# A change to a kernel

A Trainium2 kernel in raw Bass. Each change is traced through the code before it is run; then its result is given, and at the end why.

## The inputs

From the reference program:

~~~python
D_MODEL = 1024
BATCH = 1
SEQ = 2048
DEPTH = 1
DEC_BATCH = 8
DEC_SEQ = 8
PAST_LEN = 8192
PAGE_SIZE = 128
N_HEADS = 8
N_KV_HEADS = 2
HEAD_DIM = 64
GQA_GROUP = N_HEADS // N_KV_HEADS
N_IDX_HEADS = 8
D_IDX = 64
TOPK_MAX = 256
HGRN_HEADS = 4
HGRN_DK = 128
HGRN_DV = 128
HGRN_CHUNK = 64
NUM_BUCKETS = 32
MAX_EXACT = 16
MAX_DISTANCE = 128
ATTN_WIDTH = N_HEADS * HEAD_DIM
HGRN_WIDTH = HGRN_HEADS * HGRN_DV
MIX_WIDTH = ATTN_WIDTH + HGRN_WIDTH
D_FF = 4 * D_MODEL
QUERY_BLOCK = 128
EPS = 1e-6
kernel_name = "hymba_dsa_hgrn2_sandwich_step"
_drawn_inputs = setup_inputs
def setup_inputs(seed: int = 0) -> dict:
    key = jax.random.key(seed)
    ks = jax.random.split(key, 24)
    n_pages = PAST_LEN // PAGE_SIZE
    used = DEC_BATCH * n_pages
    n_phys = used + max(1, used // 4)
    proj = sum(_split_sizes())
    def nrm(k, shape, scale=1.0):
        return jax.random.normal(k, shape, dtype=jnp.float32) * scale
    def gain(k, shape):
        return 1.0 + nrm(k, shape, 0.02)
    page_table = jax.random.permutation(ks[0], n_phys)[:used].reshape(DEC_BATCH, n_pages).astype(jnp.int32)
    return {
        "x_prompt": nrm(ks[1], (BATCH, SEQ, D_MODEL)),
        "x_sample": nrm(ks[2], (DEC_BATCH, DEC_SEQ, D_MODEL)),
        "cache_k": nrm(ks[3], (DEPTH, n_phys, PAGE_SIZE, N_KV_HEADS, HEAD_DIM)),
        "cache_v": nrm(ks[4], (DEPTH, n_phys, PAGE_SIZE, N_KV_HEADS, HEAD_DIM)),
        "cache_idx_k": nrm(ks[5], (DEPTH, n_phys, PAGE_SIZE, D_IDX)),
        "state_hgrn": nrm(ks[6], (DEPTH, DEC_BATCH, HGRN_HEADS, HGRN_DK, HGRN_DV), 0.5),
        "page_table": page_table,
        "rel_bias": nrm(ks[7], (NUM_BUCKETS, N_HEADS), 0.5),
        "hgrn_lb_logits": nrm(ks[8], (DEPTH + 1, HGRN_HEADS * HGRN_DK)),
        "norm_pre_mix": gain(ks[9], (DEPTH, D_MODEL)),
        "norm_post_mix": gain(ks[10], (DEPTH, D_MODEL)),
        "norm_pre_mlp": gain(ks[11], (DEPTH, D_MODEL)),
        "norm_post_mlp": gain(ks[12], (DEPTH, D_MODEL)),
        "w_in": nrm(ks[13], (DEPTH, D_MODEL, proj), D_MODEL ** -0.5),
        "w_out": nrm(ks[14], (DEPTH, MIX_WIDTH, D_MODEL), MIX_WIDTH ** -0.5),
        "hgrn_out_norm": gain(ks[15], (DEPTH, HGRN_WIDTH)),
        "w_up": nrm(ks[16], (DEPTH, D_MODEL, D_FF), D_MODEL ** -0.5),
        "w_down": nrm(ks[17], (DEPTH, D_FF, D_MODEL), D_FF ** -0.5),
    }
def setup_inputs(seed=0):
    import zlib
    import numpy as np
    out = dict(_drawn_inputs(seed))
    spreads = {}
    factors = {'norm_post_mix': 10.737,
     'norm_pre_mlp': 37.81,
     'norm_post_mlp': 61.421,
     'hgrn_out_norm': 10.901,
     'rel_bias': 3.639,
     'cache_k': 3.232}
    for name, (base, spread) in spreads.items():
        noise = np.random.default_rng([zlib.crc32(name.encode()), seed]).standard_normal(out[name].shape)
        drawn = base * np.exp(spread * noise) if base else spread * noise
        out[name] = __import__('jax').numpy.asarray(drawn.astype(out[name].dtype))
    for name, factor in factors.items():
        out[name] = (out[name] * factor).astype(out[name].dtype)
    return out
~~~

## The kernel

This version passes the check below. Parts that the changes do not touch are left out, as marked.

~~~python
import math
from contextlib import ExitStack
import numpy as np
import concourse.bass as bass
from concourse import mybir
F32 = mybir.dt.float32
F32R = mybir.dt.float32r
BF16 = mybir.dt.bfloat16
I32 = mybir.dt.int32
ALU = mybir.AluOpType
ACT = mybir.ActivationFunctionType
AX = mybir.AxisListType
D = 1024
T = 2048
NS, TS = 8, 8
TA = T + NS * TS
P = 128
KD = D // P
HEADS, KVH, DH = 8, 2, 64
GROUP = HEADS // KVH
IH, DI = 8, 64
RH, DK = 4, 128
# ... lines 23 to 28 left out
C_Q, C_K, C_V, C_QI, C_KI, C_WI, C_RQ, C_RF, C_RI, C_RG, PROJ = np.cumsum(
# ... lines 30 to 33 left out
SKEW = 3 * P
LEVELS = 7
LEAST_K = 1e-37
ST = 512
NST = T // ST
class Chain:
    def __init__(self, eng, sem, base=0):
        self.eng, self.sem, self.base, self.n = eng, sem, base, 0
# ... lines 42 to 45 left out
def memory(nc, ctx):
    def sb(name, shape, dt=F32):
        return ctx.enter_context(nc.sbuf_tensor(name, shape, dt))
    def ps(name, shape, dt=F32):
        return ctx.enter_context(nc.psum_tensor(name, shape, dt))
    def sem(name):
        return nc.alloc_semaphore(name)
    return sb, ps, sem
# ... lines 54 to 60 stand in the diff
    SR = NS * TS
    KINDS = ("kv", "rg", "rf", "q", "rq", "qi", "ri")
    BY_ROWS = ("kv", "rg", "ri")
    NK = len(KINDS)
    PER = 4 * NK
    ALL = PER * NST
    END = NST - 1
    with ExitStack() as ctx:
        sb, ps, sem = memory(nc, ctx)
# ... lines 70 to 72 left out
        aT, aT_s = sb("hT", [P, 2, 2, KD, ST], F32R), sb("hT_sample", [P, KD, 2, SR], F32R)
# ... lines 74 to 80 stand in the diff
        qst = sb("q_stage", [P, 4, ST])
# ... lines 82 to 86 left out
        kst, bst = sb("k_stage", [P, 2, ST]), sb("b_stage", [P, 2, ST])
        gst, exg = sb("g_stage", [P, 4, ST]), sb("exp_neg_g", [P, 4, ST])
# ... lines 89 to 96 left out
        ident_in, gain_in, const_rdy, fold_in = sem("a_ident"), sem("a_gain"), sem("a_const"), sem("a_fold")
        w_in = [sem(f"a_w{b}") for b in range(RAW)]
        x0_in = [sem(f"a_x0{t}") for t in range(4)]
        hi_rdy, lo_rdy, w_used, u_done = sem("a_whi"), sem("a_wlo"), sem("a_wused"), sem("a_u")
        x_rdy, xs_in = sem("a_x_rdy"), sem("a_xs")
        sq_done, rs_done, rs_in = sem("a_sq"), sem("a_rs"), sem("a_rsin")
        h_rdy, turned, h_hi, h_lo = sem("a_h"), sem("a_hTps"), sem("a_hThi"), sem("a_hTlo")
        sq_s, rs_s, rs_s_in, hs_rdy, turned_s, hs_hi, hs_lo = (sem(f"a_s_{n}") for n in ("sq", "rs", "rsin", "h", "ps", "hi", "lo"))
        kv_rdy, g_mul, exf_done, q_rdy, rq_rdy, qi_rdy, v_rdy = (sem(f"a_{n}") for n in ("kv", "gmul", "exf", "q", "rq", "qi", "v"))
# ... lines 106 to 111 stand in the diff
        chain, lb_exp, one_rdy = sem("a_chain"), sem("a_lbexp"), sem("a_one")
# ... lines 113 to 136 left out
        with nc.Block() as block:
            @block.sync
            def _(sp):
# ... lines 140 to 156 left out
                def out(dst, src, done):
                    sp.dma_start(dst, src).then_inc(done, 16)
# ... lines 159 to 163 left out
                def store(i, p):
                    tok = slice(i * ST, (i + 1) * ST)
# ... lines 166 to 177 left out
                    if 12 <= p < 20:
                        c = (p - 12) // 2
                        if p % 2 == 0:
                            sp.wait_ge(k_rdy, 4 * i + c + 1)
                            out(sc["rkT"][c, :, tok], kst[:, c % 2, :], k_out[c % 2])
# ... lines 183 to 188 stand in the diff
                            out(sc["qT" if p == 15 else "qiT"][c, :, tok], qst[:, c, :], q_out[c])
# ... lines 190 to 196 left out
                def store_sample(p):
                    own = slice(T, TA)
# ... lines 199 to 233 left out
                for e in range(ALL + 3):
# ... lines 235 to 237 left out
                    if e >= 3:
                        store(*divmod(e - 3, PER))
                        if (e - 3) // PER == END:
                            store_sample((e - 3) % PER)
# ... lines 242 to 248 stand in the diff
                    sp.wait_ge(b_out[b], 32 * NST)
# ... lines 250 to 252 left out
            def _(pool):
                pool.dma_start(xs[:, :], io["x_sample"].rearrange("b t (o d) -> (b t) o d", o=1)[:, 0, :]).then_inc(xs_in, 16)
                for i in range(1, NST):
                    pool.wait_ge(turned, KD * i)
# ... lines 257 to 262 stand in the diff
                def hi(g):
# ... lines 264 to 282 left out
                def turned_high(i, k, b):
                    act.wait_ge(turned, KD * i + k + 1)
                    act.activation(aT[:, i % 2, 0, k, :], acc[:, b, :], ACT.Copy, scale=gain[:, k:k + 1]).then_inc(h_hi, 1)
                def leave(i, kind, n):
# ... lines 287 to 294 stand in the diff
                            act.wait_ge(r_rdy, 4 * i - 3 + n)
# ... lines 296 to 313 left out
                def sample(p):
# ... lines 315 to 344 left out
                        act.activation(flat(qist_s[:, :, :]), turned_rows("qi"), ACT.Copy, scale=0.125).then_inc(qi_s_rdy, 1)
# ... lines 346 to 352 stand in the diff
                hi(1)
# ... lines 354 to 356 left out
                for i in range(NST):
                    for p in range(PER):
# ... lines 359 to 366 left out
                        if 12 <= p < 20 and p % 2:
                            c = (p - 13) // 2
                            act.wait_ge(f_rdy, 4 * i + c + 1)
                            act.wait_ge(k_out[c % 2], 16 * (2 * i + c // 2))
# ... lines 371 to 376 stand in the diff
                        if (i, p) == (0, 0):
# ... lines 378 to 399 left out
            def _(dve):
# ... lines 401 to 458 left out
                def decay(i, c):
# ... lines 460 to 465 stand in the diff
                    one_over(e)
# ... lines 467 to 471 left out
                def sample(p):
# ... lines 473 to 478 left out
                        dve.tensor_tensor(gst_s, acc[0:SR, bank_s("rg"), :], ghb[0:SR, :], ALU.mult).then_inc(g_mul_s, 1)
# ... lines 480 to 497 left out
                    if p == 25:
                        dve.wait_ge(g_mul_s, 1)
# ... lines 500 to 505 stand in the diff
# ... lines 506 to 566 left out
            def _(pe):
# ... lines 568 to 614 left out
                for i in range(NST):
                    h = aT[:, i % 2, :, :, :]
                    for p in range(PER):
# ... lines 618 to 668 left out
                        if i < END and p >= 19 and p < 27:
# ... lines 670 to 677 left out
# ... lines 678 to 697 stand in the diff
# ... lines 698 to 701 left out
        AT = sb("pair_weights", [P, 2, RH, P])
        S = sb("state", [P, RH, P])
        mx = sb("mix_rows", [P, 2, RH, P])
        junk = sb("squares", [P, P])
# ... lines 706 to 717 stand in the diff
        ms_rdy, rs_done, mix_rdy, done = sem("r_ms"), sem("r_rs"), sem("r_mixr"), sem("r_done")
# ... lines 719 to 727 stand in the diff
            for par in range(2):
                body(NCH - 2 + par, NCH // 2 - 1, par)
# ... lines 730 to 736 stand in the diff
# ... lines 737 to 739 left out
        with nc.Block() as block:
            @block.sync
            def _(sp):
                def turned(dst, src, g, par, done):
                    sp.dma_start(dst[:, par, :, :], sc[src][:, :, bass.ds(g * P, P)].rearrange("h p t -> p h t")).then_inc(done[par], 16)
# ... lines 745 to 750 stand in the diff
                    sp.dma_start(vt[:, par, :, :].rearrange("p h v -> p (h v)"),
                                 sc["ri"][bass.ds(g * P, P), :]).then_inc(qv_in[par], 16)
                def load_gate(g, par):
                    sp.dma_start(gt[:, par, :, :].rearrange("p h v -> p (h v)"),
                                 sc["rg"][bass.ds(g * P, P), :]).then_inc(gate_rdy[par], 16)
                def store(g, par):
                    sp.wait_ge(done, g + 1)
# ... lines 758 to 774 stand in the diff
                            sp.dma_start(ahead[dst].ap(), io[n]).then_inc(x_ld, 16)
                        sp.wait_ge(x_zero, 2)
# ... lines 777 to 812 left out
                sp.dma_start(io["state_prompt"].rearrange("o b h d v -> d (o b h) v"), S[:, :, :]).then_inc(st_out, 16)
# ... lines 814 to 828 stand in the diff
                        m = 1 << l
                        if not (isinstance(g, int) and g == 0 and n < 3):
# ... lines 831 to 833 left out
                        _, bs, ref = halves(flat(bt[:, par, :, :]), l)
# ... lines 835 to 841 stand in the diff
                act.preload_act_table_set("natural_log_exp_and_others")
                act.dma_start(ahead["pages"][:, :], io["pages_by_half"]).then_inc(x_pages, 16)
# ... lines 844 to 850 left out
                def roots(g):
                    act.wait_ge(ms_rdy, g + 1)
                    act.activation(st[:, 2, :], st[:, 1, :], ACT.Ln).then_inc(rs_done, 1)
                    act.wait_ge(rs_done, 3 * g + 1)
# ... lines 855 to 873 stand in the diff
# ... lines 874 to 877 left out
                    for n in range(1, LEVELS):
# ... lines 879 to 886 left out
# ... lines 887 to 894 stand in the diff
                        act.wait_ge(s_done, g)
# ... lines 896 to 922 stand in the diff
# ... lines 923 to 938 left out
                def mix(g, j, par):
# ... lines 940 to 943 left out
                    for h in range(RH):
                        dve.scalar_tensor_tensor(mx[:, par, h, :], pO[:, par, h * P:(h + 1) * P], st[:, 3, h:h + 1],
                                                 gt[:, par, h, :], ALU.mult, ALU.mult).then_inc(mix_rdy, 1)
# ... lines 947 to 958 stand in the diff
                    def pick(slot):
                        dve.wait_ge(lv_done, SLOTS * g + slot + 1)
                        dve.wait_ge(cp_done, SLOTS * g + slot)
# ... lines 962 to 973 stand in the diff
                    dve.wait_ge(eb_done, g + 1)
                    dve.wait_ge(qv_in[par], 32 * j + 32)
# ... lines 976 to 978 left out
                    for n in range(LEVELS):
                        dve.wait_ge(exp_done, LEVELS * g + n + 1)
# ... lines 981 to 995 stand in the diff
                    pick(SLOTS - 1)
# ... lines 997 to 1004 stand in the diff
# ... lines 1005 to 1007 left out
            def _(pe):
                def body(g, j, par):
                    pe.wait_ge(k_in[par], 16 * j + 16)
                    pe.wait_ge(qv_in[par], 32 * j + 32)
                    def bank_free(slot):
                        if not (isinstance(g, int) and g == 0 and slot < 4):
                            pe.wait_ge(cp_done, SLOTS * g + slot - 3)
                        return lv[:, (slot + 2 * par) % 4, :]
# ... lines 1016 to 1024 stand in the diff
                                mm = pe.matmul(o[r:r + m, s + m:s + 2 * m], X[:, ORDER[n], s:s + m], X[:, ORDER[n], s + m:s + 2 * m],
                                               start=True, stop=True, skip_group_check=True)
# ... lines 1027 to 1040 stand in the diff
                                kdt = pe.transpose(pT[:, h * P:(h + 1) * P], kd[:, h, :], ident[:, :])
# ... lines 1042 to 1061 left out
WIDTH = [(i + 1) * P for i in range(NT)]
# ... lines 1063 to 1072 left out
def search_columns(dt, at):
# ... lines 1074 to 1080 stand in the diff
        gidx = sb("gather_idx", [P, NS, 8], I32)
        gkv = sb("gather_kv", [P, NS, 4], I32)
        keep = {n: sb(n, [P, w], I32) for n, w in (("F", NSRCH), ("flip", NSRCH), ("F_s", 1), ("flip_s", 1))}
        with ExitStack() as place:
            at = memory(nc, place)[0]
            at("ahead_skip", [P, SOFF[NT] + NEWC + 2 * T + 4 * IH * P + NT * IH + 3 * P + 64])
            ahead = {n: at(n, shape, dt) for n, shape, dt in (
                ("identX", [P, P], F32), ("pages", [P, NS], I32), ("odd_half", [P, 2], F32), ("base", [P, 2, NS], I32),
                ("qi_blocks", [P, NS, P], F32), ("wi_rows", [P, NS], F32), ("same_query", [P, 2, TS], F32),
                ("wi_blocks", [P, NS, P], F32), ("ki_new", [P, NS, TS], F32), ("unseen", [P, TS], I32), ("ki_rows", [P, 4, ST], F32))}
        with ExitStack() as place:
            at = memory(nc, place)[0]
            at("probs_skip", [P, PROBS_SKIP // 4])
            probs = at("probs", [P, 2, GROUP, T])
            entry = {"near": probs[:, 1, 1, :].rearrange("p (h w) -> p h w", h=HEADS),
                     "q": probs[:, 1, 2, 0:HEADS * P].rearrange("p (h t) -> p h t", h=HEADS),
# ... lines 1097 to 1103 stand in the diff
                sb = memory(nc, sctx)[0]
                score_s = sb("scoreS", [P, NEWC])
                first = {n: sb(n, shape, dt) for n, shape, dt in (
                    ("kiT", [P, T], F32), ("ki_high", [P, T], F32R), ("qi_rows", [P, 2, IH, P], F32), ("qi_parts", [P, 2, IH, P], F32R),
                    ("wi", [P, NT, IH], F32), ("later", [P, P], I32), ("bits", [P, 32], I32), ("bits_negated", [P, 32], I32),
                    ("fold", [P, P], F32), ("fold_twice", [P, P], F32))}
                own_semaphores(nc, index_sample, io, sc, score_s, gidx, first, ahead)
                own_semaphores(nc, score_prompt_and_search_sample, io, sc, score, score_s, keep, first)
                own_semaphores(nc, mark_sample, io, score_s, bad_s, keep)
            own_semaphores(nc, attend_sample_and_search_prompt, io, sc, bad_s, gkv, score, keep)
            own_semaphores(nc, mark_prompt_and_recur_sample, io, sc, score, keep, entry)
        own_semaphores(nc, attend_prompt, io, sc, probs, entry)
def load_index_queries(eng, sc, qr, n, done):
    i, b = SEARCHED[n], n % 2
    for half in range(2):
        src = sc["qiT"][:, 64 * half:64 * half + 64, i * P:(i + 1) * P].rearrange("b p t -> p b t")
        for r in range(0, P, 64):
            eng.dma_start(qr[r:r + 64, b, half:IH:2, :], src).then_inc(done, 16)
def score_prompt_and_search_sample(nc, io, sc, score, score_s, keep, first):
    UNITS = [(i, c, w, h) for i in SEARCHED for c, w in ([(0, WIDTH[i])] if WIDTH[i] <= 2 * ST else [(0, 2 * ST), (2 * ST, WIDTH[i] - 2 * ST)])
# ... lines 1124 to 1126 left out
        sb, ps, sem = memory(nc, ctx)
# ... lines 1128 to 1131 left out
        later = first["later"]
        dots = ps("dots", [P, DB, 2 * ST])
        pc, bt = ps("folded_counts", [P, ST])[:, 0:1], ps("bias_turned", [P, ST])[:, 0:SKEW]
# ... lines 1135 to 1146 left out
        fold, fold2, biti, bitn = (first[n] for n in ("fold", "fold_twice", "bits", "bits_negated"))
# ... lines 1148 to 1278 left out
def mark_prompt_and_recur_sample(nc, io, sc, score, keep, entry):
    LV = 3
# ... lines 1281 to 1285 left out
        sb, ps, sem = memory(nc, ctx)
# ... lines 1287 to 1298 left out
        later = sb("laterC", [P, P], I32)
        const_rdy, chain, side_rdy, F_rdy, bad_rdy = (sem("b_" + n) for n in ("const", "chain", "side", "F", "bad"))
# ... lines 1301 to 1303 left out
        ident, lmask, ind = sb("identS", [P, P]), sb("level_masksS", [P, LEVELS + 1, P], I32), sb("seq_of", [NQ, NS])
        S0 = sb("states", [P, NS * RH, P])
        eb, qe, kd = (sb(n, [P, RH, NQ]) for n in ("s_exp_b", "s_q_exp_b", "s_kd"))
        X = sb("s_factors", [P, LV, RH * NQ])
        AT, kdn, Vm = sb("s_pairs", [NQ, RH, NQ]), sb("s_kd_rows", [NQ, RH, P]), sb("v_by_seq", [NQ, NS, RH * P])
# ... lines 1309 to 1313 left out
        pick, ns_mm, ns_add = sem("s_pick"), sem("s_nsmm"), sem("s_nsadd")
# ... lines 1315 to 1545 left out
        sb, ps, sem = memory(nc, ctx)
# ... lines 1547 to 1550 left out
        bias = sb("bias_parts", [P, 2, HEADS, 2 * P], F32R)
        near, V, k_first, ident, fold = (entry[n] for n in ("near", "v", "k", "ident", "fold"))
        ET = sb("probs_T", [P, 3, 2, ST], F32R)
        OT = sb("attn_T", [P, 2, ST])
        least = sb("least_so_far", [P, 2, 4])
# ... lines 1556 to 1562 left out
        k_rdy = sem("p_k")
# ... lines 1564 to 1577 left out
        chunks = [(u, c) for u, (i, h) in enumerate(UNITS) for c in range(0, WIDTH[i], ST)]
# ... lines 1579 to 1900 left out
        sb, ps, sem = memory(nc, ctx)
        ident, qb, wd, e2, W, kn, unseen, G = (ahead[n] for n in (
            "identX", "qi_blocks", "wi_rows", "same_query", "wi_blocks", "ki_new", "unseen", "ki_rows"))
# ... lines 1904 to 2068 left out
        sb, ps, sem = memory(nc, ctx)
# ... lines 2070 to 2072 left out
        before, own = sb("y_before", [P, NG, P]), sb("y_own", [P, 2, Y * P])
        total, upto, base, zero = (sb(n, [P, P]) for n in ("y_total", "y_upto", "y_base", "y_zero"))
        own_new = sb("y_own_new", [P, TS])
        side, t = sb("y_side", [P, NEWC], BF16), sb("y_t", [P, 2, Y * P], BF16)
        fold, back, backb = sb("y_fold", [P, P]), sb("y_back", [P, P]), sb("y_back_bf", [P, P], BF16)
# ... lines 2078 to 2168 left out
        sb, ps, sem = memory(nc, ctx)
        ident = sb("identZ", [P, P])
        qb = sb("q_blocks", [P, NS, HQ])
# ... lines 2172 to 2175 left out
        turned = sb("turned", [P, TB, ST])
# ... lines 2177 to 2184 left out
        k_in, v_in = [sem(f"z_k{b}") for b in range(KB)], [sem(f"z_v{b}") for b in range(VB)]
# ... lines 2186 to 2506 left out
SR = NS * TS
# ... lines 2508 to 2525 left out
    RAW, SLOTS, AHEAD, UP_BANKS = 12, NPROD, 5, 8
# ... lines 2527 to 2537 left out
    ORDER = (P6, P7, P4, P1, P5, P2, P3)
# ... lines 2539 to 2549 left out
        _, _, sem = memory(nc, ctx)
# ... lines 2551 to 2610 left out
        a_in, b_in = [sem(f"d_a{b}") for b in range(A_RAW)], [sem(f"d_b{b}") for b in range(B_RAW)]
# ... lines 2612 to 2615 left out
        w_hi, w_lo, w_used = sem("d_w_hi"), sem("d_w_lo"), sem("d_w_used")
# ... lines 2617 to 2721 left out
                def load_b(m):
                    ph, j = divmod(m, HALF_K)
                    i, kp = ORDER[ph // 2], HALF_K * (ph % 2) + j
                    if m >= B_RAW:
                        sp.wait_ge(b_lo, m - B_RAW + 1)
                    if i in DOWN_PLAIN:
                        o, c = DOWN_PLAIN[i]
                        src = down[:, o, kp, c, :]
                    else:
                        src = sc["wt"][DOWN_SUMS[i], kp, :, :]
                    sp.dma_start(braw[:, m % B_RAW, :], src).then_inc(b_in[m % B_RAW], 16)
# ... lines 2733 to 3441 left out
_OUTS = [("y_prompt", (1, T, D)), ("y_sample", (NS, TS, D)),
         ("k_prompt", (1, 1, T, KVH, DH)), ("v_prompt", (1, 1, T, KVH, DH)), ("idx_k_prompt", (1, 1, T, DI)),
# ... lines 3444 to 3450 stand in the diff
def constants():
# ... lines 3452 to 3454 left out
    large = MAX_EXACT + (np.log(nf / np.float32(MAX_EXACT)) / np.float32(math.log(MAX_DIST / MAX_EXACT))
                         * np.float32(BUCKETS - MAX_EXACT)).astype(np.int32)
# ... lines 3457 to 3463 stand in the diff
    bits = np.array([1 << b for b in range(30, -1, -1)] + [0], np.uint32)
# ... lines 3465 to 3487 left out
    return {**sample, "ident": np.eye(P, dtype=np.float32), "least_count": wide(np.array(least, np.float32)),
# ... lines 3489 to 3495 stand in the diff
        for n in ("k", "v"):
            io[f"{n}_{g}"] = io[f"{n}_{g}"].rearrange("o b t n d -> (o b t) (n d)")
        io[f"idx_k_{g}"] = io[f"idx_k_{g}"].rearrange("o b t d -> (o b t) d")
# ... lines 3499 to 3506 stand in the diff
    from concourse.bass_utils import run_bass_kernel_spmd
# ... lines 3508 to 3511 left out
    io = {n: nc.dram_tensor("in_" + n, a.shape, mybir.dt.from_np(a.dtype), kind="ExternalInput").ap() for n, a in arrays.items()}
    for n, shape in _OUTS:
        io[n] = nc.dram_tensor("out_" + n, shape, F32, kind="ExternalOutput").ap()
    sc = {n: nc.dram_tensor("scratch_" + n, shape, F32).ap() for n, shape in _SCRATCH.items()}
    sc["bad"] = nc.dram_tensor("scratch_bad", (P, OFF[NT]), BF16).ap()
# ... lines 3517 to 3519 left out
~~~

## The check

Each version is built for the chip and then run in the instruction-level simulator with its race detector on. The run must end, and the outputs must be finite and agree with the reference within bounds. A version can fail by a data race, a semaphore race, a deadlock, NaN or inf, wrong values, a read of memory that it has not written, or a refusal by the build. The simulator fills memory that was never written with NaN and refuses most reads of bytes that still belong to an earlier tile.

## Change 1, to the kernel above

~~~diff
--- before.py
+++ after.py
@@ -54,7 +54,7 @@
 def own_semaphores(nc, stage, *args):
     with nc.cleanup_on_exit():
         stage(nc, *args)
-def projections(nc, io, sc):
+def projections(nc, io, sc, head):
     RAW = 3
     CW = 2 * ST
     KV = 328
@@ -74,7 +74,7 @@
         ident = sb("identA", [P, P])
         gain = sb("gain_pre_mix", [P, KD])
         lbl, lbt = sb("lb_logits", [P, 2, RH]), sb("lb_work", [P, 4, RH])
-        fold, one = sb("foldA", [P, SR]), sb("oneA", [P, 1])
+        fold, one, least = sb("foldA", [P, SR]), sb("oneA", [P, 1]), sb("least_k", [P, 1])
         smask, smask_s = sb("scan_mask", [P, ST]), sb("scan_mask_sample", [P, RH, SR])
         stat, stat_s = sb("row_stats", [P, 4, 4]), sb("row_stats_sample", [SR, 4])
         junk = sb("squares_in", [P, D], BF16)
@@ -106,6 +106,8 @@
         freed_by = {"kv": kv_rdy, "rg": g_mul, "rf": exf_done, "q": q_rdy, "rq": rq_rdy, "qi": qi_rdy, "ri": v_rdy}
         expg_done, g_rdy, exr_done, r_rdy = sem("a_expg"), sem("a_grdy"), sem("a_exr"), sem("a_rrdy")
         f_rdy, ln_done, k_rdy, b_rdy = sem("a_f"), sem("a_ln"), sem("a_krdy"), sem("a_brdy")
+        lnk_done, bk_rdy, head_in = sem("a_lnk"), sem("a_bkrdy"), sem("a_head")
+        bk_out = [sem(f"a_bkout{c}") for c in range(4)]
         kT_ps, kT_rdy, kT_out = sem("a_kTps"), sem("a_kTrdy"), [sem(f"a_kTout{j}") for j in range(2)]
         q_out, kv_out, v_out, g_out, r_out = ([sem(f"a_{n}out{t}") for t in range(4)] for n in ("q", "kv", "v", "g", "r"))
         k_out, b_out = ([sem(f"a_{n}out{b}") for b in range(2)] for n in "kb")
@@ -183,6 +185,10 @@
                         else:
                             sp.wait_ge(b_rdy, 4 * i + c + 1)
                             out(sc["rbT"][c, :, tok], bst[:, c % 2, :], b_out[c % 2])
+                    if p in (14, 16, 18, 20):
+                        c = (p - 14) // 2
+                        sp.wait_ge(bk_rdy, 4 * i + c + 1)
+                        out(sc["rbkT"][c, :, tok], exg[:, c, :], bk_out[c])
                     if p in (15, 23):
                         for c in range(4):
                             sp.wait_ge(q_rdy if p == 15 else qi_rdy, 4 * i + c + 1)
@@ -242,7 +248,7 @@
                 for t in range(4):
                     sp.wait_ge(q_out[t], 32 * NST)
                     sp.wait_ge(kv_out[t], 64 * NST)
-                    for s in (v_out, g_out, r_out):
+                    for s in (v_out, g_out, r_out, bk_out):
                         sp.wait_ge(s[t], 16 * NST)
                 for b in range(2):
                     sp.wait_ge(k_out[b], 32 * NST)
@@ -257,6 +263,24 @@
                     pool.dma_start(xt[:, :, :], io["x_prompt"][0, i * ST:(i + 1) * ST, :].rearrange("(t p) d -> p t d", p=P)).then_inc(x_rdy, 16)
                 pool.wait_ge(xs_in, 16)
                 pool.wait_ge(x_rdy, 16 * END)
+                pool.wait_ge(w_used, PER * END)
+                for b in range(2):
+                    pool.wait_ge(k_out[b], 32)
+                    pool.wait_ge(b_out[b], 32)
+                for c in range(4):
+                    pool.wait_ge(bk_out[c], 16)
+                    pool.wait_ge(r_out[c], 16)
+                for par in range(2):
+                    own = slice(par * P, (par + 1) * P)
+                    for dst, src in (("r_k", "rkT"), ("r_b", "rbT"), ("b_less_log_k", "rbkT"), ("r_q", "rqT")):
+                        pool.dma_start(head[dst][:, par, :, :], sc[src][:, :, own].rearrange("h p t -> p h t")).then_inc(head_in, 16)
+                    pool.wait_ge(v_out[par], 16)
+                    pool.wait_ge(g_out[par], 16)
+                    for dst, src in (("r_v", "ri"), ("r_g", "rg")):
+                        pool.dma_start(head[dst][:, par, :, :].rearrange("p h v -> p (h v)"), sc[src][own, :]).then_inc(head_in, 16)
+                for dst, src in (("identR", "ident"), ("level_mask_joined", "levels_joined"), ("level_masks_second", "levels_second")):
+                    pool.dma_start(head[dst].ap(), io[src]).then_inc(head_in, 16)
+                pool.wait_ge(head_in, 16 * 15)
             @block.scalar
             def _(act):
                 act.preload_act_table_set("natural_log_exp_and_others")
@@ -287,8 +311,7 @@
                     z = acc[:, bank(i, kind, n), :]
                     wait_unit(act, i, kind, n)
                     if kind == "rg":
-                        if i:
-                            act.wait_ge(g_rdy, 4 * i - 3 + n)
+                        act.wait_ge(bk_out[n], 16 * i)
                         act.activation(exg[:, n, :], z, ACT.Exp, scale=-1.0).then_inc(expg_done, 1)
                     elif kind == "rf":
                         if i:
@@ -346,7 +369,7 @@
                     if p == 27:
                         act.wait_ge(sT_ps, NK)
                         act.activation(vst_s, acc[0:SR, bank_s("ri"), :], ACT.Copy).then_inc(v_s_rdy, 1)
-                act.wait_ge(one_rdy, 1)
+                act.wait_ge(one_rdy, 2)
                 squares(0)
                 roots(0)
                 hi(0)
@@ -371,6 +394,9 @@
                             act.activation(kst[:, c % 2, :], fw[:, 0, :], ACT.Relu, bias=one[:, 0:1], scale=-1.0).then_inc(k_rdy, 1)
                             act.wait_ge(b_rdy, 4 * i + c)
                             act.activation(fw[:, 1, :], fw[:, 0, :], ACT.Ln).then_inc(ln_done, 1)
+                            act.wait_ge(k_rdy, 4 * i + c + 1)
+                            act.wait_ge(g_rdy, 4 * i + c + 1)
+                            act.activation(exg[:, c, :], kst[:, c % 2, :], ACT.Ln, bias=least[:, 0:1]).then_inc(lnk_done, 1)
                         hi(PER * i + p + 2)
                         if p % 4 == 3 and kind != "kv":
                             leave(i, kind, 3)
@@ -460,6 +486,9 @@
                     dve.wait_ge(ln_done, 4 * i + c + 1)
                     dve.wait_ge(b_out[c % 2], 16 * (2 * i + c // 2))
                     dve.tensor_tensor_scan(bst[:, c % 2, :], smask[:, :], fw[:, 1, :], 0.0, ALU.mult, ALU.add).then_inc(b_rdy, 1)
+                    dve.wait_ge(lnk_done, 4 * i + c + 1)
+                    dve.wait_ge(b_rdy, 4 * i + c + 1)
+                    dve.tensor_tensor(exg[:, c, :], bst[:, c % 2, :], exg[:, c, :], ALU.subtract).then_inc(bk_rdy, 1)
                 def query(i, c):
                     e = ex[:, c, :]
                     dve.wait_ge(exr_done, 4 * i + c + 1)
@@ -500,6 +529,7 @@
                         one_over(exg_s)
                         dve.tensor_tensor(gst_s, gst_s, exg_s, ALU.mult).then_inc(g_s_rdy, 1)
                 dve.memset(one[:, :], 1.0).then_inc(one_rdy, 1)
+                dve.memset(least[:, :], LEAST_K).then_inc(one_rdy, 1)
                 mean(0)
                 rows(0)
                 lo(0)
@@ -678,20 +708,17 @@
                             turn(i + 1, k, 6 + k % 2)
                         if i == END and p in (13, 17, 21, 25):
                             fold_sample(KINDS[p // 4 - 1])
-def recurrence_prompt(nc, io, sc, gidx, gkv, ahead):
+def recurrence_prompt(nc, io, sc, gidx, gkv, ahead, head):
     NCH = T // P
-    ORDER = [6, 5, 0, 1, 2, 3, 4]
-    SLOTS = LEVELS - 1
+    ORDER = [6, 5, 4, 0, 1, 2, 3]
+    JOINED = 3
+    SLOTS = 1 + LEVELS - JOINED
     SUBS = 2 * (LEVELS - 1)
     with ExitStack() as ctx:
         sb, ps, sem = memory(nc, ctx)
-        qt, kt, bt = (sb(n, [P, 2, RH, P]) for n in ("r_q", "r_k", "r_b"))
-        vt, gt = sb("r_v", [P, 2, RH, P]), sb("r_g", [P, 2, RH, P])
-        ident = sb("identR", [P, P])
-        joined = sb("level_mask_joined", [P, 1, P], I32)
-        second = sb("level_masks_second", [P, SLOTS - 1, RH * P // 2], I32)
-        lk, least = sb("log_k", [P, RH, P]), sb("least_k", [P, 1])
-        bk = sb("b_less_log_k", [P, 2, RH, P])
+        qt, kt, bt, bk, vt, gt = (head[n] for n in ("r_q", "r_k", "r_b", "b_less_log_k", "r_v", "r_g"))
+        ident, joined, second = (head[n] for n in ("identR", "level_mask_joined", "level_masks_second"))
+        sb("head_inputs", [P, (HEAD_SKIP + HEAD_BYTES - BEFORE_HEAD) // 4])
         mid = sb("minus_b_mid", [P, 2, RH])
         dif = sb("less_ref", [P, 2, RH * P])
         X = sb("level_factors", [P, LEVELS, RH * P])
@@ -706,12 +733,11 @@
         st = sb("head_stats", [P, 4, RH])
         lv = ps("levels", [P, 4, RH * P])
         pT, pO, pS = ps("kd_T", [P, RH * P]), ps("o", [P, 2, RH * P]), ps("s_new", [P, RH * P])
-        const_rdy, ident_rdy = sem("r_const"), sem("r_ident")
         k_in, b_in, qv_in = ([sem(f"r_{n}_in{b}") for b in range(2)] for n in ("k", "b", "qv"))
         gate_rdy = [sem(f"r_gate{b}") for b in range(2)]
         mix_out = [sem(f"r_mix{b}") for b in range(2)]
         sub_done, exp_done, eb_done = sem("r_sub"), sem("r_exp"), sem("r_eb")
-        least_rdy, lk_rdy, bk_rdy, kd_rdy = sem("r_least"), sem("r_lk"), sem("r_bk"), sem("r_kd")
+        kd_rdy = sem("r_kd")
         x_rdy, lv_done, cp_done = sem("r_x"), sem("r_lv"), sem("r_cp")
         qe_rdy, kdT_done, kdn_rdy = sem("r_qe"), sem("r_kdT"), sem("r_kdn")
         o_done, s_done, s_rdy, sq_done = sem("r_o"), sem("r_s"), sem("r_srdy"), sem("r_sq")
@@ -719,9 +745,11 @@
         vy_rdy, root_rdy, spare, st_out = sem("r_vy"), sem("r_root"), sem("r_spare"), sem("r_stout")
         x_zero, x_pages, x_base, x_idx, x_ld, x_rows = (sem("r_x_" + n) for n in ("zero", "pages", "base", "idx", "ld", "rows"))
         qb, wd, kn = (ahead[n] for n in ("qi_blocks", "wi_rows", "ki_new"))
-        def chunks(eng, body):
+        def chunks(eng, body, between=None):
             for par in range(2):
                 body(par, 0, par)
+                if between:
+                    between(par)
             with eng.Fori(1, NCH // 2 - 1) as j:
                 for par in range(2):
                     body(2 * j + par, j, par)
@@ -730,7 +758,7 @@
         def is_last(g):
             return isinstance(g, int) and g == NCH - 1
         def slot_of(n):
-            return max(n - 1, 0)
+            return max(n - JOINED + 1, 0)
         def halves(a, l):
             m = 1 << l
             v = a.rearrange("p (n w) -> p n w", w=2 * m)
@@ -745,6 +773,7 @@
                 def load_k(g, par):
                     turned(kt, "rkT", g, par, k_in)
                 def load_b(g, par):
+                    turned(bk, "rbkT", g, par, b_in)
                     turned(bt, "rbT", g, par, b_in)
                 def load_qv(g, par):
                     turned(qt, "rqT", g, par, qv_in)
@@ -758,17 +787,11 @@
                     sp.sem_inc(spare, 1)
                     sp.dma_start(sc["mix"][bass.ds(g * P, P), 512:1024],
                                  mx[:, par, :, :].rearrange("p h v -> p (h v)")).then_inc(mix_out[par], 16)
-                load_k(0, 0)
-                load_b(0, 0)
-                load_qv(0, 0)
-                sp.dma_start(joined[:, :, :], io["levels_joined"]).then_inc(const_rdy, 16)
-                sp.dma_start(second[:, :, :], io["levels_second"]).then_inc(const_rdy, 16)
-                sp.dma_start(ident[:, :], io["ident"]).then_inc(ident_rdy, 16)
-                load_k(1, 1)
-                load_b(1, 1)
-                load_qv(1, 1)
-                load_gate(0, 0)
-                load_gate(1, 1)
+                for par in range(2):
+                    sp.sem_inc(k_in[par], 16)
+                    sp.sem_inc(b_in[par], 32)
+                    sp.sem_inc(qv_in[par], 32)
+                    sp.sem_inc(gate_rdy[par], 16)
                 def index_inputs(r2):
                     if r2 == 0:
                         for dst, n in (("identX", "ident"), ("same_query", "same_query"), ("unseen", "unseen_new")):
@@ -814,15 +837,8 @@
                 sp.wait_ge(st_out, 16)
             @block.gpsimd
             def _(pool):
-                pool.memset(qb[:, :, :], 0.0).then_inc(x_zero, 1)
-                pool.memset(kn[:, :, :], 0.0).then_inc(x_zero, 1)
-                pool.wait_ge(x_idx, 12)
-                for n in range(4):
-                    pool.indirect_dma_start(ahead["ki_rows"][:, n, :], None, io["cache_idx_k"][0].rearrange("a (c r) d -> (a c) (r d)", c=16),
-                                            bass.IndirectOffsetOnAxis(ap=gidx[:, n, 0:1], axis=0)).then_inc(x_rows, 16)
                 def body(g, j, par):
-                    pool.wait_ge(b_in[par], 16 * j + 16)
-                    pool.wait_ge(bk_rdy, g + 1)
+                    pool.wait_ge(b_in[par], 32 * j + 32)
                     pool.sem_inc(spare, 1)
                     for n in range(1, LEVELS):
                         l = ORDER[n]
@@ -835,7 +851,16 @@
                         ref = ref.to_broadcast([P, RH * P // (2 * m), m])
                         pool.tensor_tensor(of, ref, kf, ALU.subtract).then_inc(sub_done, 1)
                         pool.tensor_tensor(os, bs, ref, ALU.subtract).then_inc(sub_done, 1)
-                chunks(pool, body)
+                def index_rows(par):
+                    if par == 0:
+                        pool.memset(qb[:, :, :], 0.0).then_inc(x_zero, 1)
+                        pool.memset(kn[:, :, :], 0.0).then_inc(x_zero, 1)
+                    else:
+                        pool.wait_ge(x_idx, 12)
+                        for n in range(4):
+                            pool.indirect_dma_start(ahead["ki_rows"][:, n, :], None, io["cache_idx_k"][0].rearrange("a (c r) d -> (a c) (r d)", c=16),
+                                                    bass.IndirectOffsetOnAxis(ap=gidx[:, n, 0:1], axis=0)).then_inc(x_rows, 16)
+                chunks(pool, body, index_rows)
                 pool.wait_ge(x_rows, 64)
             @block.scalar
             def _(act):
@@ -855,19 +880,14 @@
                     act.activation(st[:, 3, :], st[:, 2, :], ACT.Exp, scale=-0.5).then_inc(rs_done, 1)
                     act.wait_ge(rs_done, 3 * g + 2)
                     act.activation(st[:, 2, :], st[:, 3, :], ACT.Square).then_inc(rs_done, 1)
-                def log_k(g, j, par):
-                    act.wait_ge(k_in[par], 16 * j + 16)
-                    act.wait_ge(bk_rdy, g)
-                    act.activation(lk[:, :, :], kt[:, par, :, :], ACT.Ln, bias=least[:, 0:1]).then_inc(lk_rdy, 1)
                 def body(g, j, par):
                     first = isinstance(g, int) and g == 0
                     def decayed(h):
                         return act.activation(kd[:, h, :], bk[:, par, h, :], ACT.Exp, bias=bt[:, par, h, P - 1:P], scale=-1.0)
-                    act.wait_ge(b_in[par], 16 * j + 16)
+                    act.wait_ge(b_in[par], 32 * j + 32)
                     if not (isinstance(g, int) and g < 2):
                         act.wait_ge(s_rdy, g - 1)
                     act.activation(eb[:, par, :, :], bt[:, par, :, :], ACT.Exp).then_inc(eb_done, 1)
-                    act.wait_ge(bk_rdy, g + 1)
                     if not first:
                         act.wait_ge(lv_done, SLOTS * (g - 1) + 1)
                     H = P // 2
@@ -887,8 +907,6 @@
                         if n == 2:
                             decayed(2)
                             decayed(3).then_inc(kd_rdy, 1)
-                            if not is_last(g):
-                                log_k(g + 1, j + par, 1 - par)
                         if n == 3 and not first:
                             squares(g - 1, 1 - par)
                     if not first:
@@ -896,27 +914,14 @@
                         roots(g - 1)
                     act.wait_ge(kdT_done, g + 1)
                     act.activation(kdn[:, :, :].rearrange("p h t -> p (h t)"), pT[:, :], ACT.Copy).then_inc(kdn_rdy, 1)
-                act.wait_ge(least_rdy, 1)
-                log_k(0, 0, 0)
                 chunks(act, body)
                 squares(NCH - 1, 1)
                 roots(NCH - 1)
             @block.vector
             def _(dve):
-                dve.memset(least[:, :], LEAST_K).then_inc(least_rdy, 1)
                 dve.memset(AT[:, :, :, :], 0.0).then_inc(spare, 1)
                 dve.memset(S[:, :, :], 0.0).then_inc(spare, 1)
                 dve.wait_ge(spare, 2)
-                pages, odd, base = (ahead[n] for n in ("pages", "odd_half", "base"))
-                dve.wait_ge(x_pages, 32)
-                dve.tensor_scalar(base[:, 0, :], pages[:, :], 16.0, odd[:, 0:1], ALU.mult, ALU.add).then_inc(x_base, 1)
-                dve.tensor_scalar(base[:, 1, :], pages[:, :], 8.0, odd[:, 1:2], ALU.mult, ALU.add).then_inc(x_base, 1)
-                dve.wait_ge(x_base, 2)
-                for c in range(8):
-                    dve.tensor_scalar(gidx[:, :, c], base[:, 0, :], float(c), None, ALU.add).then_inc(x_idx, 1)
-                for c in range(4):
-                    dve.tensor_scalar(gkv[:, :, c], base[:, 1, :], float(c), None, ALU.add).then_inc(x_idx, 1)
-                dve.wait_ge(x_idx, 12)
                 dve.sem_inc(mix_out[1], 16)
                 def add_state(g, par):
                     dve.wait_ge(o_done, g + 1)
@@ -947,12 +952,8 @@
                     dve.wait_ge(mix_rdy, RH * g + RH)
                     dve.sem_inc(done, 1)
                 def middle(g, j, par):
-                    dve.wait_ge(b_in[par], 16 * j + 16)
+                    dve.wait_ge(b_in[par], 32 * j + 32)
                     dve.tensor_scalar(mid[:, par, :], bt[:, par, :, P // 2 - 1], -1.0, None, ALU.mult).then_inc(spare, 1)
-                def less_log_k(g, par):
-                    dve.wait_ge(lk_rdy, g + 1)
-                    dve.sem_inc(spare, 1)
-                    dve.tensor_tensor(bk[:, par, :, :], bt[:, par, :, :], lk[:, :, :], ALU.subtract).then_inc(bk_rdy, 1)
                 def body(g, j, par):
                     first = isinstance(g, int) and g == 0
                     q = qt[:, par, :, :]
@@ -962,12 +963,10 @@
                         dve.sem_inc(spare, 1)
                         level = lv[:, (slot + 2 * par) % 4, :]
                         if slot == 0:
-                            if first:
-                                dve.wait_ge(const_rdy, 32)
                             dve.copy_predicated(AT[:, par, :, :], joined[:, :, :].to_broadcast([P, RH, P]),
                                                 level.rearrange("p (h t) -> p h t", h=RH)).then_inc(cp_done, 1)
                         else:
-                            l = ORDER[slot + 1]
+                            l = ORDER[slot + JOINED - 1]
                             _, out, _ = halves(flat(AT[:, par, :, :]), l)
                             _, of, _ = halves(level, l)
                             dve.copy_predicated(out, second[:, slot - 1, :].rearrange("p (n m) -> p n m", m=1 << l), of).then_inc(cp_done, 1)
@@ -981,15 +980,14 @@
                         _, x, _ = halves(X[:, ORDER[n], :], ORDER[n])
                         _, qs, _ = halves(flat(q), ORDER[n])
                         dve.tensor_tensor(x, x, qs, ALU.mult).then_inc(x_rdy, 1)
-                        if n >= 2:
-                            pick(n - 2)
+                        if n >= JOINED:
+                            pick(n - JOINED)
                         if n == 3 and not first:
                             add_state(g - 1, 1 - par)
                         if n == 4 and not first:
                             mean(g - 1)
                         if n == 4 and not is_last(g):
                             middle(g + 1, j + par, 1 - par)
-                            less_log_k(g + 1, 1 - par)
                     if not first:
                         root_one(g - 1)
                         root_two(g - 1)
@@ -997,8 +995,19 @@
                     if not first:
                         mix(g - 1, j - 1 + par, 1 - par)
                 middle(0, 0, 0)
-                less_log_k(0, 0)
-                chunks(dve, body)
+                def index_rows(par):
+                    if par == 1:
+                        return
+                    pages, odd, base = (ahead[n] for n in ("pages", "odd_half", "base"))
+                    dve.wait_ge(x_pages, 32)
+                    dve.tensor_scalar(base[:, 0, :], pages[:, :], 16.0, odd[:, 0:1], ALU.mult, ALU.add).then_inc(x_base, 1)
+                    dve.tensor_scalar(base[:, 1, :], pages[:, :], 8.0, odd[:, 1:2], ALU.mult, ALU.add).then_inc(x_base, 1)
+                    dve.wait_ge(x_base, 2)
+                    for c in range(8):
+                        dve.tensor_scalar(gidx[:, :, c], base[:, 0, :], float(c), None, ALU.add).then_inc(x_idx, 1)
+                    for c in range(4):
+                        dve.tensor_scalar(gkv[:, :, c], base[:, 1, :], float(c), None, ALU.add).then_inc(x_idx, 1)
+                chunks(dve, body, index_rows)
                 add_state(NCH - 1, 1)
                 mean(NCH - 1)
                 root_one(NCH - 1)
@@ -1016,9 +1025,9 @@
                     o = bank_free(0)
                     for h in range(RH):
                         pe.matmul(o[:, h * P:(h + 1) * P], kt[:, par, h, :], qt[:, par, h, :], start=True, stop=True, skip_group_check=True)
-                    for n in range(2):
+                    pe.wait_ge(x_rdy, LEVELS * g + JOINED)
+                    for n in reversed(range(JOINED)):
                         m = 1 << ORDER[n]
-                        pe.wait_ge(x_rdy, LEVELS * g + n + 1)
                         for h in range(RH):
                             for s in range(h * P, (h + 1) * P, 2 * m):
                                 r = s - h * P
@@ -1027,14 +1036,12 @@
                     mm.then_inc(lv_done, 1)
                     for slot in range(1, SLOTS):
                         o = bank_free(slot)
-                        pe.wait_ge(x_rdy, LEVELS * g + slot + 2)
+                        pe.wait_ge(x_rdy, LEVELS * g + slot + JOINED)
                         for h in range(RH):
-                            x = X[:, ORDER[slot + 1], h * P:(h + 1) * P]
+                            x = X[:, ORDER[slot + JOINED - 1], h * P:(h + 1) * P]
                             mm = pe.matmul(o[:, h * P:(h + 1) * P], x, x, start=True, stop=True)
                         mm.then_inc(lv_done, 1)
                         if slot == 3:
-                            if isinstance(g, int) and g == 0:
-                                pe.wait_ge(ident_rdy, 16)
                             pe.wait_ge(kd_rdy, g + 1)
                             pe.wait_ge(kdn_rdy, g)
                             for h in range(RH):
@@ -1074,7 +1081,11 @@
     nd0 = (len(dt) - 1) // 2
     return nd0, dt[:nd0] + at + dt[nd0:]
 PROBS_SKIP = 136000
-def attention(nc, io, sc):
+HEAD_SKIP, BEFORE_HEAD = 49152, 8800
+HEAD_TILES = (*((n, [P, 2, RH, P], F32) for n in ("r_q", "r_k", "r_b", "b_less_log_k", "r_v", "r_g")), ("identR", [P, P], F32),
+              ("level_mask_joined", [P, 1, P], I32), ("level_masks_second", [P, LEVELS - 3, RH * P // 2], I32))
+HEAD_BYTES = 4 * sum(math.prod(shape[1:]) for _, shape, _ in HEAD_TILES)
+def attention(nc, io, sc, head):
     with ExitStack() as ctx:
         sb, _, _ = memory(nc, ctx)
         bad_s = sb("badS", [P, NEWC], BF16)
@@ -1097,7 +1108,7 @@
                      "k": probs[:, 1, 2, HEADS * P:].rearrange("p (n t) -> p n t", n=KVH),
                      "v": probs[:, 1, 3, :].rearrange("p (i n d) -> p i n d", i=NT, n=KVH),
                      "ident": at("identP", [P, P])[:, :], "fold": at("foldP", [P, DH])[:, :]}
-        own_semaphores(nc, recurrence_prompt, io, sc, gidx, gkv, ahead)
+        own_semaphores(nc, recurrence_prompt, io, sc, gidx, gkv, ahead, head)
         with ExitStack() as pctx:
             score = memory(nc, pctx)[0]("score", [P, SOFF[NT]])
             with ExitStack() as sctx:
@@ -3444,7 +3455,7 @@
          ("state_prompt", (1, 1, RH, DK, DK)),
          ("k_sample", (1, NS, TS, KVH, DH)), ("v_sample", (1, NS, TS, KVH, DH)), ("idx_k_sample", (1, NS, TS, DI)),
          ("state_sample", (1, NS, RH, DK, DK))]
-_SCRATCH = {"qT": (4, P, TA), "qiT": (4, P, TA), "rqT": (RH, P, TA), "rkT": (RH, P, TA), "rbT": (RH, P, TA),
+_SCRATCH = {"qT": (4, P, TA), "qiT": (4, P, TA), "rqT": (RH, P, TA), "rkT": (RH, P, TA), "rbT": (RH, P, TA), "rbkT": (RH, P, T),
             "ri": (TA, 512), "rg": (TA, 512), "wi": (TA, IH), "kT": (P, TA), "kiT": (P, TA), "mix": (TA, D), "skew": (HEADS, P, SKEW),
             "x1": (TA, D), "hT_s": (P, KD * NS * TS), "xc": (2, 7, P, 4, 512), "hs": (7, 8, P, 16, 128),
             "ws": (16, 4, P, 512), "wt": (4, 16, P, 512)}
@@ -3457,7 +3468,7 @@
     bucket = np.where(n < MAX_EXACT, n, np.minimum(large, BUCKETS - 1))
     lev = np.stack([t == s] + [((t // (2 * m)) == (s // (2 * m))) & ((t % (2 * m)) < m) & ((s % (2 * m)) >= m)
                     for m in (1 << np.arange(LEVELS))], 1)
-    halves = [lev[:, l + 1, :].reshape(P, P >> (l + 1), 2 << l)[:, :, 1 << l:].reshape(P, P // 2) for l in range(LEVELS - 2)]
+    halves = [lev[:, l + 1, :].reshape(P, P >> (l + 1), 2 << l)[:, :, 1 << l:].reshape(P, P // 2) for l in range(LEVELS - 3)]
     second = np.stack([np.tile(a, (1, RH)) for a in halves], 1).astype(np.int32)
     dt_, at_ = split_search()
     least = [2 * TOPK - 1 - WIDTH[i] if i in at_ else TOPK for i in search_columns(dt_, at_)[1]]
@@ -3489,7 +3500,7 @@
             "bit_values": wide(bits.astype(np.float32)), "bits": wide(bits.view(np.int32)),
             "bits_negated": wide((bits ^ np.uint32(1 << 31)).view(np.int32)), "scan_mask": scan, "scan_mask_sample": scan_s,
             "bucket_of": (np.arange(BUCKETS)[:, None] == bucket[None, :]).astype(np.float32),
-            "levels": lev.astype(np.int32), "levels_joined": (lev[:, 0:1] | lev[:, 6:7] | lev[:, 7:8]).astype(np.int32), "levels_second": second, "later": (s > t).astype(np.int32)}
+            "levels": lev.astype(np.int32), "levels_joined": (lev[:, 0:1] | lev[:, 5:6] | lev[:, 6:7] | lev[:, 7:8]).astype(np.int32), "levels_second": second, "later": (s > t).astype(np.int32)}
 def views(io):
     io = dict(io)
     for g in ("prompt", "sample"):
@@ -3499,8 +3510,12 @@
     return io
 def trunk(nc, io, sc):
     io = views(io)
-    own_semaphores(nc, projections, io, sc)
-    attention(nc, io, sc)
+    with ExitStack() as place:
+        at = memory(nc, place)[0]
+        at("head_skip", [P, HEAD_SKIP // 4])
+        head = {n: at(n, shape, dt) for n, shape, dt in HEAD_TILES}
+    own_semaphores(nc, projections, io, sc, head)
+    attention(nc, io, sc, head)
     own_semaphores(nc, output_and_mlp, io, sc)
 def kernel(**inputs):
     import concourse.bacc as bacc
~~~

### Trace

1. Hunks in order.
   - `own_semaphores`/`projections`: takes `head`. New tile `least` [P,1]. New semaphores `lnk_done`, `bk_rdy`, `head_in`, `bk_out[4]`.
   - SP: stores `exg[:, c, :]` to `rbkT` and waits for it at the end.
   - Pool in projections: 15 DMAs into `head` tiles.
   - ACT: the `rg` leave waits on `bk_out`; a second `Ln` goes into `exg`; `one_rdy` becomes 2.
   - DVE: subtract into `exg`; memset of `least`.
   - `recurrence_prompt`: `ORDER`, `JOINED = 3`, `SLOTS` 6 to 5. Inputs come from `head`, under a `head_inputs` reservation. `const_rdy`, `ident_rdy`, `least_rdy`, `lk_rdy`, `bk_rdy` are removed. `chunks` gains `between`. `b_in` counts 32 per load. SP posts the first counts by `sem_inc`.
   - Pool and DVE index work moves behind chunk 0 or 1; `log_k` and `less_log_k` are gone.
   - PE: three levels joined in slot 0.
   - Constants, `_SCRATCH` and `trunk` follow.

2. Head addresses. `HEAD_BYTES` = 4*(6*1024 + 128 + 128 + 4*256) = 4*7424 = 29696, so the tiles lie at 49152..78848. The recurrence skips (49152+29696-8800) bytes after 8800 and ends at the same 78848. The tiles before it are partly sized in omitted lines. `hT` parity 0 is 2*8*512*4 = 32768 bytes and would hold the head. The allocations before `hT` are omitted, so its exact base cannot be set down.

3. Head loads. `pool.wait_ge(w_used, PER * END)` is 84. If `w_used` counts one per unit, that is the end of pass i=2, the last parity-0 pass. Each `k_out[b]` gets 2*16 per pass, and ACT waits for `16 * (2 * i + c // 2)` before refilling, so 32 means both stores of pass 0 have landed. `bk_out[c]` gets 16 per pass. The reads cover tokens 0..255, inside pass 0. DMA count: 2*(4+2)+3 = 15, which matches `16 * 15`.

4. `exg` reuse. ACT writes ln k after `k_rdy` and `g_rdy` 4i+c+1. DVE subtracts after `lnk_done` and `b_rdy` 4i+c+1. SP stores after `bk_rdy`. The next `rg` leave waits `bk_out[n]` at 16*i, which closes the prompt cycle. Could `exg_s` be a view of `exg`? Its definition is omitted; nothing is concluded. `least` is written before `one_rdy` reaches 2, and ACT waits for 2.

5. Masks and levels. `ORDER = [6,5,4,0,1,2,3]` joins levels 6, 5, 4, whose masks are `lev` 7, 6, 5; `levels_joined` has those and the diagonal. Slots 1..4 use `ORDER[slot+2]` = 0..3, and `second[:, slot-1]` holds levels 0..3. For m=16 the output starts at r = 0, 32, 64, 96, the quadrant starts that the Trainium skill's TensorE page names. The rectangles are disjoint, and each matmul with `start=True` clears bits, not data (the PSUM page), so the diagonal stays.

6. Slot counts. DVE at n=3..6 picks slots 0..3, then `pick(4)`. PE slot s needs `x_rdy` 7g+s+3; at n=s+3 DVE has already posted 7g+s+4. No cycle there.

7. Banks. With SLOTS=5, g=0 uses banks 0,1,2,3,0 and g=1 starts in bank (0+2)%4 = 2. `bank_free(0)` at g=1 waits only `cp_done` >= 5-3 = 2, while the pick of bank 2 at g=0 is the third. Is that a race? The output matmul of chunk g needs all five picks in `AT`. It cannot be deferred behind the slots of g+1, because `add_state(g)` at n=3 there waits for `o_done` before DVE makes the later factors. Nothing stands between PE's `bank_free` definition and slot 0 either. So it falls at the end of body g, and whatever wait protects `AT` there must cover all five picks. That wait itself is in omitted lines.

8. Input counts. SP posts 16, 32, 32, 16 per parity. `load_b` now makes two DMAs, 32, and every printed `b_in` wait is `32 * j + 32`. For j=0 this is 32 and for j=1 it is 64. These agree.

9. Moved index work. DVE computes `gidx` after its chunk 0; Pool waits `x_idx` 12 after its chunk 1, then gathers. SP's `x_zero` wait needs Pool's chunk 0, which depends only on head data and ACT. No cycle in the printed lines.

10. Waits lost with the removed block. Pool's body formerly read
   `pool.wait_ge(b_in[par], 16 * j + 16)`, `pool.wait_ge(bk_rdy, g + 1)`, `pool.sem_inc(spare, 1)`.
   Now the middle wait is gone. Who waits on `spare`? DVE's start:
   `dve.memset(AT...).then_inc(spare, 1)`, `dve.memset(S...).then_inc(spare, 1)`, `dve.wait_ge(spare, 2)`.
   In the old code, `bk_rdy` could reach 1 only from `less_log_k(0, 0)`, which DVE issued after that wait. Pool's first increment of `spare` was therefore ordered behind it.

11. The new start by hand. SP runs `sp.sem_inc(b_in[0], 32)` at once, with no DMA before it. Pool's first instruction is now `wait_ge(b_in[0], 32)`, since its memsets and the `x_idx` wait moved into `index_rows`. It passes, and Pool does `sem_inc(spare, 1)`. DVE may still be in the `AT` memset of 1024 elements per partition. The value 2 can then come from Pool plus the `AT` memset, with the `S` memset unfinished. After SP's `b_in[1]` increment Pool's second body could add another once its subtractions run.

12. Does another line order Pool behind DVE's wait? Body 0 of Pool has no other wait before the increment. The stage entry orders both engines from the previous stage, not from each other. SP waits on nothing before its `sem_inc` calls. So Pool's increment and DVE's `wait_ge(spare, 2)` are unordered on every schedule, and different pairs of increments can meet the wait. The guarded data (`AT`, `S` zeros) loses the protection of this wait as a consequence; the VectorE page says that same-engine order alone does not make a read after write safe.

13. Weighing. The open points in steps 2, 4 and 7 rest on omitted lines and are only possible faults. The `spare` fault stands wholly in printed lines and is met at the very start of the recurrence, before any value could go wrong. The forecast is a semaphore race on `spare`: a wait for 2 that Pool's increment can now help meet.

Verdict before the run: it fails with a semaphore race (chance of passing: 7 in 100).

### Result

The version failed with a semaphore race.

~~~text
SemaphoreRace: DVE (I-7037) waits for semaphore $130 r_spare >= 2, which can be met by DVE (I-7034) (incremented it to 1), Pool (I-6444) (incremented it to 2) and also by DVE (I-7034) (incremented it to 1), DVE (I-7035) (incremented it to 3): on hardware the wait may pass after either.
~~~

## Trying a fix

Steps 10 to 12 hold: I-7034 and I-7035 are DVE's memsets, I-6444 is Pool's increment of `r_spare`. The zeros need a private semaphore. The removed `bk_rdy` wait also ordered ACT behind `middle(0, 0, 0)`, whose result ACT likely reads in left-out lines; `mid` gets a count too.

~~~diff
--- before.py
+++ after.py
@@ -738,5 +738,5 @@
         mix_out = [sem(f"r_mix{b}") for b in range(2)]
         sub_done, exp_done, eb_done = sem("r_sub"), sem("r_exp"), sem("r_eb")
-        kd_rdy = sem("r_kd")
+        kd_rdy, zeroed, mid_rdy = sem("r_kd"), sem("r_zeroed"), sem("r_mid")
         x_rdy, lv_done, cp_done = sem("r_x"), sem("r_lv"), sem("r_cp")
         qe_rdy, kdT_done, kdn_rdy = sem("r_qe"), sem("r_kdT"), sem("r_kdn")
@@ -889,4 +889,5 @@
                         act.wait_ge(s_rdy, g - 1)
                     act.activation(eb[:, par, :, :], bt[:, par, :, :], ACT.Exp).then_inc(eb_done, 1)
+                    act.wait_ge(mid_rdy, g + 1)
                     if not first:
                         act.wait_ge(lv_done, SLOTS * (g - 1) + 1)
@@ -920,7 +921,7 @@
             @block.vector
             def _(dve):
-                dve.memset(AT[:, :, :, :], 0.0).then_inc(spare, 1)
-                dve.memset(S[:, :, :], 0.0).then_inc(spare, 1)
-                dve.wait_ge(spare, 2)
+                dve.memset(AT[:, :, :, :], 0.0).then_inc(zeroed, 1)
+                dve.memset(S[:, :, :], 0.0).then_inc(zeroed, 1)
+                dve.wait_ge(zeroed, 2)
                 dve.sem_inc(mix_out[1], 16)
                 def add_state(g, par):
@@ -954,5 +955,5 @@
                 def middle(g, j, par):
                     dve.wait_ge(b_in[par], 32 * j + 32)
-                    dve.tensor_scalar(mid[:, par, :], bt[:, par, :, P // 2 - 1], -1.0, None, ALU.mult).then_inc(spare, 1)
+                    dve.tensor_scalar(mid[:, par, :], bt[:, par, :, P // 2 - 1], -1.0, None, ALU.mult).then_inc(mid_rdy, 1)
                 def body(g, j, par):
                     first = isinstance(g, int) and g == 0
~~~

Only the two memsets raise `zeroed`, so its wait has one way to pass. `middle` runs once per chunk, one chunk ahead, so `mid_rdy` reaches `g + 1` without a cycle. Two semaphores are added where the change removed five. The first fault should be gone; a hidden one may remain in the left-out lines around the head addresses, the sample's use of `exg`, or the bank reuse of step 7. Chance of passing: 73 in 100.

The patched version passed the check.

The run confirms that, with the memsets on `zeroed`, no complaint is left; the patched version was not run on a chip. The patch cures the fault and gives up no printed part of the change. The `mid_rdy` half rests on a guess at left-out lines, and no run tested it alone. For later chunks it adds little, since ACT's `kdT_done` wait already follows `middle` in DVE's order.

## Why change 1 failed

The rule comes from the check and its message: different sets of increments must not be able to meet one wait. Before the change, `pool.wait_ge(bk_rdy, g + 1)` kept Pool's increment behind DVE's wait, because DVE issued `less_log_k(0, 0)` after it. A second wait did the same: `pool.wait_ge(x_idx, 12)` stood before Pool's chunks, and DVE raised `x_idx` only after `dve.wait_ge(spare, 2)`. The change deleted the first wait and moved the second behind Pool's chunk 1, so neither covers the first increment.

On a chip the wait could pass with the `S` memset unfinished. Whether a consumer then reads bytes not yet zeroed rests on left-out lines, so harm is unclear (not run).

The trace in hindsight. The forecast was right. Steps 10 to 12 decided it, and they hold. Step 10 is incomplete: ACT's `act.wait_ge(bk_rdy, g + 1)` was deleted too and never followed. `middle` writes `mid` on DVE before `less_log_k`, so that wait also covered `mid`; ACT's reading lines are left out, and no run shows a fault there. Step 10 also names only `bk_rdy` as the old order; step 11 notes that the `x_idx` wait moved, but not that this wait alone had kept Pool's increment behind DVE's wait. Step 7 recounts correctly: 5-3 = 2, while the third pick frees bank 2. Its closure leans on left-out lines. Steps 2 and 4 also stay open in print. The failing result settles none of these; the patched version's pass shows only that the simulator raised no complaint and that the outputs stayed within the bounds.

To carry over. When a change deletes a cross-engine wait, moves it later or replaces a load by an immediate `sem_inc`, list every increment that stood behind it, including ones on a catch-all semaphore such as `spare`, and check each wait on that semaphore for a new mix; do the same for each engine whose wait was lost or moved.
